# A change to a kernel

A Trainium2 kernel in Tile for eight cores. Each change is traced through the code before it is run; then its result is given, and at the end why.

## The inputs

From the reference program:

~~~python
D_MODEL = 1024
BATCH = 1
SEQ = 256
DEPTH = 2
CHUNK = 64
N_EVEN = (DEPTH + 1) // 2
N_ODD = DEPTH // 2
CONV_DIM = D_MODEL // 2
SHORT_CONV_K = 3
HGRN_WIDTH = D_MODEL // 2
HGRN_HEAD_DIM = 128
HGRN_HEADS = HGRN_WIDTH // HGRN_HEAD_DIM
IN_SPLITS = [CONV_DIM, 2 * CONV_DIM, 3 * CONV_DIM,
             3 * CONV_DIM + HGRN_WIDTH, 3 * CONV_DIM + 2 * HGRN_WIDTH,
             3 * CONV_DIM + 3 * HGRN_WIDTH]
IN_PROJ_DIM = 3 * CONV_DIM + 4 * HGRN_WIDTH
CONF_K = 31
D_FF = 2816
N_EXPERTS = 8
TOP_K = 2
D_FF_EXPERT = 3584
EPS = 1e-6
kernel_name = "hybrid_shortconv_hgrn2_conformer_moe"
_drawn_inputs = setup_float32
def setup_float32(seed: int = 0) -> dict:
    key = jax.random.key(0)
    ks = jax.random.split(key, 32)
    D = D_MODEL
    nrm = lambda k, shape, fan_in: jax.random.normal(k, shape, jnp.float32) * (fan_in ** -0.5)
    gain = lambda k, shape: 1.0 + 0.02 * jax.random.normal(k, shape, jnp.float32)
    small = lambda k, shape: 0.01 * jax.random.normal(k, shape, jnp.float32)
    return {
        'x': jax.random.normal(ks[0], (BATCH, SEQ, D), jnp.float32),
        'ev_norm_mix': gain(ks[1], (N_EVEN, D)),
        'ev_w_in': nrm(ks[2], (N_EVEN, D, IN_PROJ_DIM), D),
        'ev_conv_w': nrm(ks[3], (N_EVEN, SHORT_CONV_K, CONV_DIM), SHORT_CONV_K),
        'hgrn_lower_bounds': 0.1 * jax.random.normal(ks[4], (DEPTH + 1, HGRN_WIDTH), jnp.float32),
        'ev_gnorm': gain(ks[5], (N_EVEN, HGRN_HEAD_DIM)),
        'ev_w_out': nrm(ks[6], (N_EVEN, D, D), D),
        'ev_norm_ffn': gain(ks[7], (N_EVEN, D)),
        'ev_ffn_w1': nrm(ks[8], (N_EVEN, D, D_FF), D),
        'ev_ffn_w3': nrm(ks[9], (N_EVEN, D, D_FF), D),
        'ev_ffn_w2': nrm(ks[10], (N_EVEN, D_FF, D), D_FF),
        'od_norm_mix': gain(ks[11], (N_ODD, D)),
        'od_w_pw1': nrm(ks[12], (N_ODD, D, 2 * D), D),
        'od_b_pw1': small(ks[13], (N_ODD, 2 * D)),
        'od_w_dw': nrm(ks[14], (N_ODD, CONF_K, D), CONF_K),
        'od_b_dw': small(ks[15], (N_ODD, D)),
        'od_ln_g': gain(ks[16], (N_ODD, D)),
        'od_ln_b': small(ks[17], (N_ODD, D)),
        'od_w_pw2': nrm(ks[18], (N_ODD, D, D), D),
        'od_b_pw2': small(ks[19], (N_ODD, D)),
        'od_norm_ffn': gain(ks[20], (N_ODD, D)),
        'od_router': nrm(ks[21], (N_ODD, D, N_EXPERTS), D),
        'od_moe_w1': nrm(ks[22], (N_ODD, N_EXPERTS, D, D_FF_EXPERT), D),
        'od_moe_w3': nrm(ks[23], (N_ODD, N_EXPERTS, D, D_FF_EXPERT), D),
        'od_moe_w2': nrm(ks[24], (N_ODD, N_EXPERTS, D_FF_EXPERT, D), D_FF_EXPERT),
        'final_norm': gain(ks[25], (D,)),
    }
def setup_float32(seed=0):
    import zlib
    import numpy as np
    out = dict(_drawn_inputs(seed))
    spreads = {}
    factors = {'ev_norm_ffn': 2.796,
     'od_b_pw1': 26.824,
     'od_b_dw': 3.247,
     'od_ln_b': 38.491,
     'od_b_pw2': 5.549,
     'od_norm_ffn': 2.941,
     'final_norm': 22.2,
     'od_ln_g': 2.863,
     'ev_gnorm': 2.939}
    for name, (base, spread) in spreads.items():
        noise = np.random.default_rng([zlib.crc32(name.encode()), seed]).standard_normal(out[name].shape)
        drawn = base * np.exp(spread * noise) if base else spread * noise
        out[name] = __import__('jax').numpy.asarray(drawn.astype(out[name].dtype))
    for name, factor in factors.items():
        out[name] = (out[name] * factor).astype(out[name].dtype)
    return out
def setup_inputs():
    return {k: jnp.asarray(v).astype(jnp.bfloat16) for k, v in setup_float32(0).items()}
~~~

## The kernel

This version passes the check below. Lines that stand in the diff are not repeated here, as marked.

~~~python
from concourse import mybir
import concourse.bass as bass
S8 = ("core_a", "core_b", "hbm")
F32 = mybir.dt.float32
F16 = mybir.dt.float16
BF16 = mybir.dt.bfloat16
I32 = mybir.dt.int32
AF = mybir.ActivationFunctionType
OP = mybir.AluOpType
EPS = 1e-6
def input_shard_spec():
    return {
        "ev_w_out": (None, None, S8),
        "ev_ffn_w1": (None, None, S8),
        "ev_ffn_w3": (None, None, S8),
        "ev_ffn_w2": (None, S8, None),
        "od_moe_w1": (None, S8, None, None),
        "od_moe_w3": (None, S8, None, None),
        "od_moe_w2": (None, S8, None, None),
    }
def kernel(tc, ins, outs):
    nc = tc.nc
    G = [list(range(8))]
    V, A, P, T, SP = nc.vector, nc.scalar, nc.gpsimd, nc.tensor, nc.sync
    pid = nc.partition_id()
    head = pid // 2
# ... lines 27 to 59 stand in the diff
            A.activation(out, tmp, AF.Exp, scale=-0.5)
        def sigm(out, z, tmp, scale=1.0, negbias=0.0):
# ... lines 62 to 126 stand in the diff
                for t in range(2):
# ... lines 128 to 134 stand in the diff
            for k in range(8):
                mm(p[:, 0:256], w[:, k, :], xg[:, k, :], k == 0, k == 7)
            return p
        pf = proj(wf, "pf")
        pss = bank("pss")
        for k in range(8):
            mm(pss[:, 0:256], ones[:], sq[:, k, :], k == 0, k == 7)
# ... lines 142 to 149 stand in the diff
        for t in range(2):
            for k in range(8):
# ... lines 152 to 185 stand in the diff
        Ac = et("Ac", (128, 3))
        V.tensor_tensor(out=Ac[:].unsqueeze(2), in0=bb4[:, 1:4, 31:32], in1=bb4[:, 0:3, 31:32], op=OP.subtract)
        A.activation(Ac[:], Ac[:], AF.Exp)
        E1 = et("E1")
        E2 = et("E2")
        D1f = D1[:].rearrange("p c l -> p (c l)")
        A.activation(E2[:], D1f, AF.Exp, scale=-1.0)
        A.activation(E1[:], D1f, AF.Exp)
        qn = et("qn")
        V.tensor_tensor(out=qn[:], in0=pq[:, 0:256], in1=Rb, op=OP.mult)
        kt = et("kt")
        V.tensor_tensor(out=kt[:], in0=kk_[:], in1=E2[:], op=OP.mult)
        qt = et("qt")
        V.tensor_tensor(out=qt[:], in0=qn[:], in1=E1[:], op=OP.mult)
        vs = et("vs", (128, 2, 128))
        vz = et("vz", (128, 2, 2, 128))
        V.memset(vz[:], 0.0)
        for t in range(2):
            V.tensor_scalar_mul(vs[:, t, :], pvv[:, t * 128:t * 128 + 128], R[:, 256 + t:257 + t])
            for h in range(2):
                V.tensor_copy(vz[64 * h:64 * h + 64, t, h, :], vs[64 * h:64 * h + 64, t, :])
        pkt = bank("pkt")
        for t in range(2):
            T.transpose(pkt[:, t * 128:t * 128 + 128], kt[:, t * 128:t * 128 + 128], identf[:])
        kT = et("kT", (128, 2, 128))
        A.activation(kT[:].rearrange("p t d -> p (t d)"), pkt[:, 0:256], AF.Copy)
        psc = bank("psc")
        for c in range(4):
            t, h = c // 2, c % 2
            mm(psc[64 * h:64 * h + 64, t * 64:t * 64 + 64], kt[:, 64 * c:64 * c + 64], qt[:, 64 * c:64 * c + 64], True, True)
        sm = et("sm", (128, 2, 128))
        V.memset(sm[:], 0.0)
        for h in range(2):
            V.copy_predicated(out=sm[64 * h:64 * h + 64, :, 64 * h:64 * h + 64], mask=mask[64 * h:64 * h + 64], data=psc[64 * h:64 * h + 64, 0:128].rearrange("p (a b) -> p a b", a=2))
        pu = bank("pu")
        mm(pu[:, 0:256], kT[:, 0, :], vz[:, 0].rearrange("p h e -> p (h e)"), True, True)
        mm(pu[:, 256:384], kT[:, 1, :], vz[:, 1, 0, :], True, True)
        Sp = et("Sp", (128, 3, 128))
        V.tensor_scalar_mul(Sp[:, 0, :], pu[:, 0:128], Ac[:, 0:1])
        SA = et("SA", (128, 2, 128))
        for c in (1, 2):
            V.tensor_scalar_mul(SA[:, c - 1, :], Sp[:, c - 1, :], Ac[:, c:c + 1])
            V.scalar_tensor_tensor(out=Sp[:, c, :], in0=pu[:, c * 128:c * 128 + 128], scalar=Ac[:, c:c + 1], in1=SA[:, c - 1, :], op0=OP.mult, op1=OP.add)
        po = bank("po")
        for t in range(2):
            mm(po[:, 128 * t:128 * t + 128], vs[:, t, :], sm[:, t, :], True, False, skip_group_check=True)
            for c in (2 * t, 2 * t + 1):
                if c:
                    mm(po[:, 64 * c:64 * c + 64], Sp[:, c - 1, :], qt[:, 64 * c:64 * c + 64], False, c == 2 * t + 1, skip_group_check=True)
        osq = et("osq", dt=BF16)
        A.activation(osq[:], po[:, 0:256], AF.Square)
        pso = bank("pso")
        mm(pso[:, 0:256], ones[:], osq[:], True, True)
        Ro = et("Ro")
        Rot = et("Rot")
        rstd(Ro[:], pso[:, 0:256], 128, Rot[:])
        yT = et("yT", dt=F16)
        zbg = et("zbg")
        V.tensor_tensor(out=zbg[:], in0=pbg[:, 0:256], in1=Rb, op=OP.mult)
        sgg = et("sgg")
# ... lines 246 to 252 stand in the diff
        R2 = et("R2")
        V.tensor_tensor(out=R2[0:64, :], in0=Rb[0:64, :], in1=Rb[0:64, :], op=OP.mult)
        ax2 = et("ax2")
        V.tensor_tensor(out=ax2[0:64, :], in0=pac[0:64, 0:256], in1=R2[0:64, :], op=OP.mult)
        cx = et("cx", (128, 258))
        V.memset(cx[0:64, 0:2], 0.0)
# ... lines 259 to 291 stand in the diff
        for r in range(8):
            mm(ph[:, 0:256], wo[:, r, :], Yg[:, r, :], False, r == 7, skip_group_check=True)
        h1s = et("h1s", dt=F16)
# ... lines 295 to 362 stand in the diff
        up = et("up", (128, 286), F16)
        V.memset(up[:, 0:30], 0.0)
        V.scalar_tensor_tensor(out=up[:, 30:286], in0=zc[:, 0, :], scalar=VT[:, 96:97], in1=sc_[:], op0=OP.add, op1=OP.mult)
        pcv = bank("pcv")
        for j in range(31):
# ... lines 368 to 391 stand in the diff
        Rl = et("Rl", (128, 32))
        Rlt = et("Rlt", (128, 32))
        rstd(Rl[:], pvr[:, 0:32], 1024, Rlt[:])
        zn = et("zn", (128, 8, 32))
        V.tensor_tensor(out=zn[:], in0=xc[:], in1=b32(VT[:, 24:32]), op=OP.mult)
# ... lines 397 to 424 stand in the diff
        lg = et("lg", (32, 8))
        V.tensor_copy(lg[:], pl[0:32, 0:8])
        m8 = et("m8", (32, 8))
        V.max(out=m8[:], in_=lg[:])
        le = et("le", (32, 8))
        V.tensor_scalar(out=le[:], in0=lg[:], scalar1=m8[:, 0:1], scalar2=None, op0=OP.subtract)
        A.activation(le[:], le[:], AF.Exp)
        gs = et("gs", (32, 8))
# ... lines 433 to 484 stand in the diff
        hf = et("hf", (128, 8, 32))
        V.tensor_tensor(out=hf[:].rearrange("p m t -> p (m t)"), in0=pfin[:, 0:256], in1=h3[:].rearrange("p m t -> p (m t)"), op=OP.add)
        sqf = et("sqf", (128, 8, 32), BF16)
        A.activation(sqf[:], hf[:], AF.Square)
        pfs = colsum(sqf, "pfs")
        Rn = et("Rn", (128, 32))
        Rnt = et("Rnt", (128, 32))
        rstd(Rn[:], pfs[:, 0:32], 1024, Rnt[:])
# ... lines 493 to 499 stand in the diff
                T.transpose(pT[0:32, m * 128:m * 128 + 128], of[:, 4 * j + m, :], identf[:])
            if j == 0:
# ... lines 502 to 508 stand in the diff
~~~

## The check

Each version is built for the chip and then run in the instruction-level simulator with its race detector on. The run must end, and the outputs must be finite and agree with the reference within bounds. A version can fail by a data race, a semaphore race, a deadlock, NaN or inf, wrong values, a read of memory that it has not written, or a refusal by the build. The simulator fills memory that was never written with NaN and refuses most reads of bytes that still belong to an earlier tile. Tile gives a tile its slot at its first write; tiles of one tag take their slots in the order in which the code first writes them, while other ready work may be reordered; a deadlock over slots is found when the kernel is built.

## Change 1, to the kernel above

~~~diff
--- before.py
+++ after.py
@@ -27,33 +27,64 @@
     def mm(out, lhsT, rhs, start, stop, **kw):
         T.matmul(out, lhsT=lhsT, rhs=rhs, start=start, stop=stop, **kw)
     with (
-        tc.sbuf_pool(name="cst", bufs=1) as cst,
-        tc.sbuf_pool(name="keep", bufs=1) as kp,
-        tc.sbuf_pool(name="work", bufs=2) as wk,
-        tc.sbuf_pool(name="wts", bufs=1) as wp,
+        tc.sbuf_pool(name="sb", bufs=1) as sb,
         tc.psum_pool(name="ps", bufs=8) as pp,
     ):
+        class Region:
+            def __init__(self, base, size):
+                self.base, self.size, self.cur = base, size, 0
+            def at(self, off, size):
+                return Region(self.base + off, size)
+            def __call__(self, shape, dt, name):
+                n = 1
+                for d in shape[1:]:
+                    n *= d
+                n = (n * mybir.dt.size(dt) + 31) // 32 * 32
+                assert self.cur + n <= self.size, (name, self.cur, n, self.size)
+                t = sb.tile(list(shape), dt, name=name, offset=self.base + self.cur)
+                self.cur += n
+                return t
+        rA = Region(0, 16 * 7168)
+        rB = Region(16 * 7168, 57344)
+        rH = Region(172032, 16384)
+        rK = Region(188416, 212800 - 188416)
+        KT = 7168
+        rS1 = rA.at(7 * KT, 9 * KT)
+        rF, rC = rA.at(14 * KT, KT), rA.at(15 * KT, KT)
+        q0, q1, q2, q3 = (rB.at(14336 * i, 14336) for i in range(4))
+        home = {}
+        for reg, names in (
+            (q0, "w13 wo xo"), (q1, "w2f pw1 Yg"), (q2, "dg Pf uT"), (q3, "H1 sqh Pr up cv Cg"),
+            (rF, "zz0 zz1 st ss pr"), (rC, "Rh Rht zc sc_ tc_"),
+            (rK, "wr wrb yT h1s h1o h2s H2 nbg iota ltri"),
+            (rH, "pw2"),
+        ):
+            for n in names.split():
+                home[n] = reg
+        cur = [rS1]
+        def AL(shape, dt, name):
+            return home.get(name, cur[0])(shape, dt, name)
         def bank(name, dt=F32):
             return pp.tile([128, 512 if dt == F32 else 1024], dt, tag="b", name=name)
         A.preload_act_table_set("natural_log_exp_and_others")
-        identf = cst.tile([128, 128], F32, name="identf")
+        identf = rK([128, 128], F32, "identf")
         P.memset(identf[:], 1.0)
         P.affine_select(out=identf[:], in_=identf[:], pattern=[[1, 128]], compare_op=OP.is_equal, fill=0.0, base=0, channel_multiplier=-1)
-        identb = cst.tile([128, 128], BF16, name="identb")
+        identb = rK([128, 128], BF16, "identb")
         V.tensor_copy(identb[:], identf[:])
-        ident16 = cst.tile([128, 128], F16, name="ident16")
+        ident16 = rK([128, 128], F16, "ident16")
         V.tensor_copy(ident16[:], identf[:])
-        ones = cst.tile([128, 128], BF16, name="ones")
+        ones = rK([128, 128], BF16, "ones")
         V.memset(ones[:], 1.0)
-        onesf = cst.tile([128, 256], F32, name="onesf")
+        onesf = AL([128, 256], F32, "onesf")
         V.memset(onesf[:], 1.0)
-        epst = cst.tile([128, 1], F32, name="epst")
+        epst = rK([128, 1], F32, "epst")
         V.memset(epst[:], EPS)
-        maskf = cst.tile([128, 2, 64], F32, name="maskf")
+        maskf = AL([128, 2, 64], F32, "maskf")
         P.memset(maskf[:], 1.0)
         for h in range(2):
             P.affine_select(out=maskf[64 * h:64 * h + 64], in_=maskf[64 * h:64 * h + 64], pattern=[[0, 2], [1, 64]], compare_op=OP.is_ge, fill=0.0, base=0, channel_multiplier=-1)
-        mask = cst.tile([128, 2, 64], I32, name="mask")
+        mask = AL([128, 2, 64], I32, "mask")
         V.tensor_copy(mask[:], maskf[:])
         def rstd(out, ss, n, tmp):
             A.activation(tmp, ss, AF.Ln, bias=epst[0:tmp.shape[0], :], scale=1.0 / n)
@@ -62,65 +93,82 @@
             A.activation(tmp, z, AF.Exp, scale=-scale, bias=negbias)
             A.activation(tmp, tmp, AF.Ln, bias=1.0)
             A.activation(out, tmp, AF.Exp, scale=-1.0)
-        def phase(name):
-            cm = tc.sbuf_pool(name=name, bufs=1, reuse_waits="tile")
-            return cm, cm.__enter__()
-        phc, ep = phase("ph1")
-        xt = ep.tile([128, 2, 1024], BF16, name="xt")
+        xt = AL([128, 2, 1024], BF16, "xt")
         for t in range(2):
             SP.dma_start(out=xt[:, t, :], in_=ins["x"][0, 128 * t:128 * t + 128, :])
-        Vr = cst.tile([128, 128], BF16, name="Vr")
+        Vr = rK([128, 128], BF16, "Vr")
         V.memset(Vr[:], 0.0)
-        for i, n in enumerate(["ev_norm_mix", "ev_norm_ffn", "od_norm_mix", "od_ln_g", "od_ln_b", "od_b_pw2", "od_norm_ffn"]):
-            A.dma_start(out=Vr[8 * i:8 * i + 8, :], in_=ins[n][0].rearrange("(k p) -> k p", p=128))
-        A.dma_start(out=Vr[56:64, :], in_=ins["final_norm"][:].rearrange("(k p) -> k p", p=128))
-        A.dma_start(out=Vr[64:95, :], in_=ins["od_w_dw"][0, :, bass.ds(pid * 128, 128)])
-        A.dma_start(out=Vr[95:96, :], in_=ins["od_b_dw"][:, bass.ds(pid * 128, 128)])
-        A.dma_start(out=Vr[96:97, :], in_=ins["od_b_pw1"][:, bass.ds(pid * 128, 128)])
-        A.dma_start(out=Vr[97:98, :], in_=ins["od_b_pw1"][:, bass.ds(pid * 128 + 1024, 128)])
+        A.dma_start(out=Vr[0:8, :], in_=ins["ev_norm_mix"][0].rearrange("(k p) -> k p", p=128))
         A.dma_start(out=Vr[98:101, :], in_=ins["hgrn_lower_bounds"][:, bass.ds(head * 128, 128)])
         A.dma_start(out=Vr[101:102, 64:128], in_=ins["ev_gnorm"][:, bass.ds((pid % 2) * 64, 64)])
         A.dma_start(out=Vr[102:105, 0:64], in_=ins["ev_conv_w"][0, :, bass.ds(pid * 64, 64)])
+        Vq = rK([128, 128], BF16, "Vq")
+        V.memset(Vq[:], 0.0)
         win = ins["ev_w_in"][0]
         def wload(t, off, n):
             SP.dma_start(out=t, in_=win[:, bass.ds(off, n)].rearrange("(k p) n -> p k n", p=128))
-        wf = ep.tile([128, 8, 128], BF16, name="wf")
+        wf = AL([128, 8, 128], BF16, "wf")
         wload(wf[:], head * 128 + 2048, 128)
-        wq = ep.tile([128, 8, 128], BF16, name="wq")
+        wq = AL([128, 8, 128], BF16, "wq")
         wload(wq[:], head * 128 + 1536, 128)
-        wi = ep.tile([128, 8, 128], BF16, name="wi")
+        wi = AL([128, 8, 128], BF16, "wi")
         wload(wi[:, :, 0:64], pid * 64 + 2624 - (pid % 2) * 128, 64)
         wload(wi[:, :, 64:128], pid * 64 + 2560, 64)
-        wac = ep.tile([128, 8, 128], BF16, name="wac")
+        wac = AL([128, 8, 128], BF16, "wac")
         wload(wac[:, :, 0:64], pid * 64, 64)
         wload(wac[:, :, 64:128], pid * 64 + 1024, 64)
-        wbg = ep.tile([128, 8, 128], BF16, name="wbg")
+        wbg = AL([128, 8, 128], BF16, "wbg")
         wload(wbg[:, :, 0:64], pid * 64 + 512, 64)
         wload(wbg[:, :, 64:128], pid * 64 + 3072, 64)
-        xo = wp.tile([128, 2, 128], BF16, name="xo")
-        SP.dma_start(out=xo[:], in_=ins["x"][0, :, bass.ds(pid * 128, 128)].rearrange("(t p) n -> p t n", p=128))
-        wo = wp.tile([128, 8, 128], BF16, name="wo")
+        for i, n in enumerate(["ev_norm_ffn", "od_norm_mix", "od_ln_g", "od_ln_b", "od_b_pw2", "od_norm_ffn"]):
+            SP.dma_start(out=Vq[8 * i + 8:8 * i + 16, :], in_=ins[n][0].rearrange("(k p) -> k p", p=128))
+        SP.dma_start(out=Vq[56:64, :], in_=ins["final_norm"][:].rearrange("(k p) -> k p", p=128))
+        SP.dma_start(out=Vq[64:95, :], in_=ins["od_w_dw"][0, :, bass.ds(pid * 128, 128)])
+        SP.dma_start(out=Vq[95:96, :], in_=ins["od_b_dw"][:, bass.ds(pid * 128, 128)])
+        SP.dma_start(out=Vq[96:97, :], in_=ins["od_b_pw1"][:, bass.ds(pid * 128, 128)])
+        SP.dma_start(out=Vq[97:98, :], in_=ins["od_b_pw1"][:, bass.ds(pid * 128 + 1024, 128)])
+        bulk = []
+        def bload(out, in_):
+            d = SP.dma_start(out=out, in_=in_)
+            if len(bulk) >= 3:
+                tc.add_manual_dep(d.ins, bulk[-3].ins.name, mybir.DependencyInfo(mybir.DependencyClass.Sync, mybir.DependencyReason.DATA), reason="bulk window")
+            bulk.append(d)
+        xo = AL([128, 2, 128], BF16, "xo")
+        bload(xo[:], ins["x"][0, :, bass.ds(pid * 128, 128)].rearrange("(t p) n -> p t n", p=128))
+        wo = AL([128, 8, 128], BF16, "wo")
         for h in range(2):
-            SP.dma_start(out=wo[64 * h:64 * h + 64], in_=ins["ev_w_out"][0, 512 * h:512 * h + 512, :].rearrange("(r p) n -> p r n", p=64))
-        w13 = wp.tile([128, 8, 2, 352], BF16, name="w13")
+            bload(wo[64 * h:64 * h + 64], ins["ev_w_out"][0, 512 * h:512 * h + 512, :].rearrange("(r p) n -> p r n", p=64))
+        w13 = AL([128, 8, 2, 352], BF16, "w13")
         for j, n in enumerate(["ev_ffn_w1", "ev_ffn_w3"]):
-            SP.dma_start(out=w13[:, :, j, :], in_=ins[n][0].rearrange("(k p) n -> p k n", p=128))
-        w2f = wp.tile([128, 3, 1024], BF16, name="w2f")
-        SP.dma_start(out=w2f[:, 0:2, :], in_=ins["ev_ffn_w2"][0, 0:256, :].rearrange("(k p) n -> p k n", p=128))
-        SP.dma_start(out=w2f[0:96, 2, :], in_=ins["ev_ffn_w2"][0, 256:352, :])
-        pw1 = wp.tile([128, 8, 2, 128], BF16, name="pw1")
+            bload(w13[:, :, j, :], ins[n][0].rearrange("(k p) n -> p k n", p=128))
+        w2f = AL([128, 3, 1024], BF16, "w2f")
+        bload(w2f[:, 0:2, :], ins["ev_ffn_w2"][0, 0:256, :].rearrange("(k p) n -> p k n", p=128))
+        bload(w2f[0:96, 2, :], ins["ev_ffn_w2"][0, 256:352, :])
+        pw1 = AL([128, 8, 2, 128], BF16, "pw1")
         for j in range(2):
-            SP.dma_start(out=pw1[:, :, j, :], in_=ins["od_w_pw1"][0, :, bass.ds(pid * 128 + 1024 * j, 128)].rearrange("(k p) n -> p k n", p=128))
-        pw2 = wp.tile([128, 8, 1024], BF16, name="pw2")
-        SP.dma_start(out=pw2[:], in_=ins["od_w_pw2"][0].rearrange("(k p) n -> p k n", p=128))
-        wrb = wp.tile([128, 8, 8], BF16, name="wrb")
-        SP.dma_start(out=wrb[:], in_=ins["od_router"][0].rearrange("(k p) n -> p k n", p=128))
+            bload(pw1[:, :, j, :], ins["od_w_pw1"][0, :, bass.ds(pid * 128 + 1024 * j, 128)].rearrange("(k p) n -> p k n", p=128))
+        wrb = AL([128, 8, 8], BF16, "wrb")
+        bload(wrb[:], ins["od_router"][0].rearrange("(k p) n -> p k n", p=128))
+        W1 = [None] * 8
+        W3 = [None] * 8
+        def wtile(k, which):
+            (W1 if which == 0 else W3)[k] = t = rA.at((8 * which + k) * KT, KT)([128, 3584], BF16, f"wm{which}{k}")
+            src = ins["od_moe_w3" if which else "od_moe_w1"][0, 0]
+            for h in range(2):
+                bload(t[:, 1792 * h:1792 * h + 1792], src[128 * k:128 * k + 128, 1792 * h:1792 * h + 1792])
+        for k in range(4):
+            wtile(k, 0)
+        pw2 = AL([128, 8, 1024], BF16, "pw2")
+        for h in range(4):
+            bload(pw2[:, 2 * h:2 * h + 2, :], ins["od_w_pw2"][0, 256 * h:256 * h + 256, :].rearrange("(k p) n -> p k n", p=128))
+        for k in range(4, 7):
+            wtile(k, 0)
         pv = bank("pv", BF16)
         T.transpose(pv[:, 0:128], Vr[:], identb[:])
-        VT = cst.tile([128, 128], F32, name="VT")
-        V.tensor_copy(VT[:], pv[:, 0:128])
-        xg = ep.tile([128, 8, 256], F16, name="xg")
-        sq = ep.tile([128, 8, 256], BF16, name="sq")
+        VS = rK([128, 128], F32, "VS")
+        V.tensor_copy(VS[:], pv[:, 0:128])
+        xg = AL([128, 8, 256], F16, "xg")
+        sq = AL([128, 8, 256], BF16, "sq")
         for kb in range(2):
             pt = bank("pt", BF16)
             for kk in range(4):
@@ -128,7 +176,7 @@
                     T.transpose(pt[:, kk * 256 + t * 128:kk * 256 + t * 128 + 128], xt[:, t, (kb * 4 + kk) * 128:(kb * 4 + kk) * 128 + 128], identb[:])
             for kk in range(4):
                 k = kb * 4 + kk
-                V.tensor_scalar_mul(xg[:, k, :], pt[:, kk * 256:kk * 256 + 256], VT[:, k:k + 1])
+                V.tensor_scalar_mul(xg[:, k, :], pt[:, kk * 256:kk * 256 + 256], VS[:, k:k + 1])
             A.activation(sq[:, kb * 4:kb * 4 + 4, :].rearrange("p k t -> p (k t)"), pt[:], AF.Square)
         def proj(w, name):
             p = bank(name)
@@ -142,8 +190,8 @@
         for t in range(2):
             for k in range(8):
                 mm(pss[:, 256 + t:257 + t], sq[:, k, t * 128:t * 128 + 128], ones[:, 0:1], k == 0, k == 7)
-        R = ep.tile([128, 258], F32, name="R")
-        Rtmp = ep.tile([128, 258], F32, name="Rtmp")
+        R = AL([128, 258], F32, "R")
+        Rtmp = AL([128, 258], F32, "Rtmp")
         rstd(R[:], pss[:, 0:258], 1024, Rtmp[:])
         pq = proj(wq, "pq")
         pvv = bank("pvv")
@@ -152,34 +200,34 @@
                 mm(pvv[:, t * 128:t * 128 + 128], xg[:, k, t * 128:t * 128 + 128], wi[:, k, :], k == 0, k == 7)
         pac = proj(wac, "pac")
         pbg = proj(wbg, "pbg")
-        lbm = cst.tile([128, 1], F32, name="lbm")
-        V.tensor_tensor(out=lbm[:], in0=VT[:, 98:99], in1=VT[:, 99:100], op=OP.max)
-        V.tensor_tensor(out=lbm[:], in0=lbm[:], in1=VT[:, 100:101], op=OP.max)
-        lbe = cst.tile([128, 3], F32, name="lbe")
-        V.tensor_scalar(out=lbe[:], in0=VT[:, 98:101], scalar1=lbm[:], scalar2=None, op0=OP.subtract)
-        lbs = cst.tile([128, 1], F32, name="lbs")
+        lbm = rK([128, 1], F32, "lbm")
+        V.tensor_tensor(out=lbm[:], in0=VS[:, 98:99], in1=VS[:, 99:100], op=OP.max)
+        V.tensor_tensor(out=lbm[:], in0=lbm[:], in1=VS[:, 100:101], op=OP.max)
+        lbe = rK([128, 3], F32, "lbe")
+        V.tensor_scalar(out=lbe[:], in0=VS[:, 98:101], scalar1=lbm[:], scalar2=None, op0=OP.subtract)
+        lbs = rK([128, 1], F32, "lbs")
         A.activation(lbe[:], lbe[:], AF.Exp, accum_out=lbs[:])
         V.reciprocal(lbs[:], lbs[:])
-        lb = cst.tile([128, 1], F32, name="lb")
+        lb = rK([128, 1], F32, "lb")
         V.tensor_tensor(out=lb[:], in0=lbe[:, 0:1], in1=lbs[:], op=OP.mult)
-        oml = cst.tile([128, 1], F32, name="oml")
+        oml = rK([128, 1], F32, "oml")
         V.tensor_scalar(out=oml[:], in0=lb[:], scalar1=-1.0, scalar2=1.0, op0=OP.mult, op1=OP.add)
+        noml = rK([128, 1], F32, "noml")
+        V.tensor_scalar(out=noml[:], in0=lb[:], scalar1=1.0, scalar2=None, op0=OP.subtract)
         def et(name, shape=(128, 256), dt=F32):
-            return ep.tile(list(shape), dt, name=name)
+            return AL(shape, dt, name)
         Rb = R[:, 0:256]
         zf = et("zf")
         V.tensor_tensor(out=zf[:], in0=pf[:, 0:256], in1=Rb, op=OP.mult)
         tf = et("tf")
         sg = et("sg")
         sigm(sg[:], zf[:], tf[:])
-        fg = et("fg")
-        V.tensor_scalar(out=fg[:], in0=sg[:], scalar1=oml[:], scalar2=lb[:], op0=OP.mult, op1=OP.add)
         lf = et("lf")
-        A.activation(lf[:], fg[:], AF.Ln)
+        A.activation(lf[:], sg[:], AF.Ln, scale=oml[:], bias=lb[:])
         bb = et("bb")
         V.tensor_tensor_scan(bb[:], onesf[:], lf[:], 0.0, op0=OP.mult, op1=OP.add)
         kk_ = et("kk_")
-        V.tensor_scalar(out=kk_[:], in0=fg[:], scalar1=-1.0, scalar2=1.0, op0=OP.mult, op1=OP.add)
+        V.tensor_scalar(out=kk_[:], in0=sg[:], scalar1=noml[:], scalar2=oml[:], op0=OP.mult, op1=OP.add)
         bb4 = bb[:].rearrange("p (c l) -> p c l", l=64)
         D1 = et("D1", (128, 4, 64))
         V.tensor_tensor(out=D1[:], in0=bb4, in1=bb4[:, :, 31:32].broadcast_to([128, 4, 64]), op=OP.subtract)
@@ -246,7 +294,7 @@
         gt_ = et("gt_")
         sigm(sgg[64:128, :], zbg[64:128, :], gt_[64:128, :])
         wg = et("wg")
-        V.scalar_tensor_tensor(out=wg[64:128, :], in0=zbg[64:128, :], scalar=VT[64:128, 101:102], in1=sgg[64:128, :], op0=OP.mult, op1=OP.mult)
+        V.scalar_tensor_tensor(out=wg[64:128, :], in0=zbg[64:128, :], scalar=VS[64:128, 101:102], in1=sgg[64:128, :], op0=OP.mult, op1=OP.mult)
         orn = et("orn")
         V.tensor_tensor(out=orn[64:128, :], in0=po[64:128, 0:256], in1=Ro[64:128, :], op=OP.mult)
         V.tensor_tensor(out=yT[64:128, :], in0=orn[64:128, :], in1=wg[64:128, :], op=OP.mult)
@@ -259,33 +307,42 @@
         V.tensor_tensor(out=cx[0:64, 2:258], in0=ax2[0:64, :], in1=pac[64:128, 0:256], op=OP.mult)
         cva = et("cva")
         cvb = et("cvb")
-        V.tensor_scalar_mul(cva[0:64, :], cx[0:64, 2:258], VT[0:64, 104:105])
-        V.scalar_tensor_tensor(out=cvb[0:64, :], in0=cx[0:64, 1:257], scalar=VT[0:64, 103:104], in1=cva[0:64, :], op0=OP.mult, op1=OP.add)
-        V.scalar_tensor_tensor(out=cva[0:64, :], in0=cx[0:64, 0:256], scalar=VT[0:64, 102:103], in1=cvb[0:64, :], op0=OP.mult, op1=OP.add)
-        V.tensor_tensor(out=yT[0:64, :], in0=cva[0:64, :], in1=zbg[0:64, :], op=OP.mult)
-        def allgather(dst, src, pat="R p f -> S p R f"):
+        V.tensor_scalar_mul(cva[0:64, :], cx[0:64, 2:258], VS[0:64, 104:105])
+        V.scalar_tensor_tensor(out=cvb[0:64, :], in0=cx[0:64, 1:257], scalar=VS[0:64, 103:104], in1=cva[0:64, :], op0=OP.mult, op1=OP.add)
+        V.scalar_tensor_tensor(out=cva[0:64, :], in0=cx[0:64, 0:256], scalar=VS[0:64, 102:103], in1=cvb[0:64, :], op0=OP.mult, op1=OP.add)
+        last_y = V.tensor_tensor(out=yT[0:64, :], in0=cva[0:64, :], in1=zbg[0:64, :], op=OP.mult)
+        pv2 = bank("pv2", BF16)
+        T.transpose(pv2[:, 0:128], Vq[:], identb[:])
+        VT = rK([128, 128], F32, "VT")
+        A.activation(VT[:], pv2[:, 0:128], AF.Copy)
+        nbg = rK([128, 1], F32, "nbg")
+        P.tensor_scalar_mul(nbg[:], VT[:, 97:98], -1.0)
+        dg = AL([128, 31, 128], BF16, "dg")
+        for j in range(31):
+            P.tensor_scalar_mul(dg[:, j, :], identb[:], VT[:, 64 + j:65 + j])
+        for k in range(8):
+            P.tensor_scalar_mul(pw1[:, k].rearrange("p j n -> p (j n)").bitcast(F16), pw1[:, k].rearrange("p j n -> p (j n)"), VT[:, 16 + k:17 + k])
+        iota = AL([128, 256], F16, "iota")
+        P.iota(iota[:], pattern=[[1, 256]], base=0, channel_multiplier=0, allow_small_or_imprecise_dtypes=True)
+        ltri = AL([128, 128], BF16, "ltri")
+        P.memset(ltri[:], 1.0)
+        P.affine_select(out=ltri[:], in_=ltri[:], pattern=[[1, 128]], compare_op=OP.is_gt, fill=0.0, base=0, channel_multiplier=-1)
+        def allgather(dst, src, pat="R p f -> S p R f", sizes=None):
             with tc.collective(replica_groups=G, shared_outs=[dst], sems=1) as cc:
-                inc = cc.remote_dma_broadcast_einops(dst, src, remote_sem=cc.sems[0], repeat=pat)
+                inc = cc.remote_dma_broadcast_einops(dst, src, remote_sem=cc.sems[0], repeat=pat, sizes=sizes)
                 cc.wait_inc(cc.sems[0], inc, acquire=[dst])
         def alltoall(dst, src):
             with tc.collective(replica_groups=G, shared_outs=[dst], sems=1) as cc:
                 inc = cc.remote_dma_broadcast_einops(dst, src, remote_sem=cc.sems[0], rearrange="R p S c -> S p R c")
                 cc.wait_inc(cc.sems[0], inc, acquire=[dst])
-        for k in range(8):
-            V.tensor_scalar_mul(w13[:, k].rearrange("p j n -> p (j n)").bitcast(F16), w13[:, k].rearrange("p j n -> p (j n)"), VT[:, 8 + k:9 + k])
-        for k in range(8):
-            V.tensor_scalar_mul(pw1[:, k].rearrange("p j n -> p (j n)").bitcast(F16), pw1[:, k].rearrange("p j n -> p (j n)"), VT[:, 16 + k:17 + k])
-        dg = wp.tile([128, 31, 128], BF16, name="dg")
-        for j in range(31):
-            V.tensor_scalar_mul(dg[:, j, :], identb[:], VT[:, 64 + j:65 + j])
-        wr = wp.tile([128, 8, 8], F32, name="wr")
-        V.tensor_copy(wr[:], wrb[:])
-        yTk = kp.tile([128, 256], F16, name="yTk")
-        V.tensor_copy(yTk[:], yT[:])
-        phc.__exit__(None, None, None)
-        phc, ep = phase("ph2")
-        Yg = ep.tile([128, 8, 256], F16, name="Yg")
-        allgather(Yg[:], yTk[:])
+        cur[0] = None
+        Yg = AL([128, 8, 256], F16, "Yg")
+        allgather(Yg[:], yT[:])
+        with tc.issue_after(last_y.ins):
+            for k in range(8):
+                V.tensor_scalar_mul(w13[:, k].rearrange("p j n -> p (j n)").bitcast(F16), w13[:, k].rearrange("p j n -> p (j n)"), VT[:, 8 + k:9 + k])
+            wr = AL([128, 8, 8], F32, "wr")
+            V.tensor_copy(wr[:], wrb[:])
         ph = bank("ph")
         for t in range(2):
             mm(ph[:, t * 128:t * 128 + 128], xo[:, t, :], identb[:], t == 0, False, skip_group_check=True)
@@ -295,68 +352,67 @@
         V.tensor_copy(h1s[:], ph[:, 0:256])
         h1o = et("h1o")
         A.activation(h1o[:], ph[:, 0:256], AF.Copy)
-        def stats(H, name):
-            s = ep.tile([128, 8, 256], BF16, name="sqh" + name)
-            A.activation(s[:, 0:4, :], H[:, 0:4, :], AF.Square)
-            V.tensor_tensor(out=s[:, 4:8, :], in0=H[:, 4:8, :], in1=H[:, 4:8, :], op=OP.mult)
-            p = bank("pst" + name)
+        for k in range(7, 8):
+            wtile(k, 0)
+        for k in range(0, 6):
+            wtile(k, 1)
+        sqh = AL([128, 8, 256], BF16, "sqh")
+        Rh, Rht = et("Rh"), et("Rht")
+        def stats(H):
+            A.activation(sqh[:, 0:4, :], H[:, 0:4, :], AF.Square)
+            V.tensor_tensor(out=sqh[:, 4:8, :], in0=H[:, 4:8, :], in1=H[:, 4:8, :], op=OP.mult)
+            p = bank("pst")
             for k in range(8):
-                mm(p[:, 0:256], ones[:], s[:, k, :], k == 0, k == 7)
-            r = et("Rh" + name)
-            rt = et("Rht" + name)
-            rstd(r[:], p[:, 0:256], 1024, rt[:])
-            return r
-        H1 = ep.tile([128, 8, 256], F16, name="H1")
+                mm(p[:, 0:256], ones[:], sqh[:, k, :], k == 0, k == 7)
+            rstd(Rh[:], p[:, 0:256], 1024, Rht[:])
+        H1 = AL([128, 8, 256], F16, "H1")
         allgather(H1[:], h1s[:])
-        uT = ep.tile([128, 3, 256], F16, name="uT")
-        Rf = None
+        uT = AL([128, 3, 256], F16, "uT")
         MT = [(0, 128), (128, 128), (256, 96)]
-        pzs = []
+        zzs = [AL([128, 2, 256], F32, f"zz{i}") for i in range(2)]
+        st, ss, pr = et("st"), et("ss"), et("pr")
         for mi, (m0, ms) in enumerate(MT):
             pz = bank("pz")
             for j in range(2):
                 for k in range(8):
                     mm(pz[0:ms, j * 256:j * 256 + 256], w13[:, k, j, m0:m0 + ms].bitcast(F16), H1[:, k, :], k == 0, k == 7)
-            if Rf is None:
-                Rf = stats(H1, "f")
-            zz = wk.tile([128, 2, 256], F32, name="zz")
-            V.tensor_tensor(out=zz[0:ms], in0=pz[0:ms, :].rearrange("p (j t) -> p j t", j=2), in1=Rf[0:ms, :].unsqueeze(1).broadcast_to([ms, 2, 256]), op=OP.mult)
-            st = wk.tile([128, 256], F32, name="st")
-            ss = wk.tile([128, 256], F32, name="ss")
+            if mi == 0:
+                stats(H1)
+            zz = zzs[mi % 2]
+            V.tensor_tensor(out=zz[0:ms], in0=pz[0:ms, :].rearrange("p (j t) -> p j t", j=2), in1=Rh[0:ms, :].unsqueeze(1).broadcast_to([ms, 2, 256]), op=OP.mult)
             sigm(ss[0:ms, :], zz[0:ms, 0, :], st[0:ms, :])
-            pr = wk.tile([128, 256], F32, name="pr")
             V.tensor_tensor(out=pr[0:ms, :], in0=zz[0:ms, 0, :], in1=zz[0:ms, 1, :], op=OP.mult)
             V.tensor_tensor(out=uT[0:ms, mi, :], in0=pr[0:ms, :], in1=ss[0:ms, :], op=OP.mult)
-        Pf = ep.tile([128, 8, 256], F16, name="Pf")
+        wtile(6, 1)
+        Pf = AL([128, 8, 256], F16, "Pf")
         for j in range(4):
             pp2 = bank("pp2")
-            for d in range(2):
-                D = 2 * j + d
+            for dd in range(2):
+                D = 2 * j + dd
                 for mi, (m0, ms) in enumerate(MT):
-                    mm(pp2[:, d * 256:d * 256 + 256], w2f[0:ms, mi, D * 128:D * 128 + 128], uT[0:ms, mi, :], mi == 0, mi == 2)
+                    mm(pp2[:, dd * 256:dd * 256 + 256], w2f[0:ms, mi, D * 128:D * 128 + 128], uT[0:ms, mi, :], mi == 0, mi == 2)
             o_ = Pf[:, 2 * j:2 * j + 2, :].rearrange("p d t -> p (d t)")
             if j % 2 == 0:
                 V.tensor_copy(o_, pp2[:])
             else:
                 A.activation(o_, pp2[:], AF.Copy)
-        Pr = ep.tile([128, 8, 256], F16, name="Pr")
+        Pr = AL([128, 8, 256], F16, "Pr")
         alltoall(Pr[:], Pf[:])
         ph2 = bank("ph2")
         for r in range(8):
             mm(ph2[:, 0:256], ident16[:], Pr[:, r, :], r == 0, r == 7)
         h2s = et("h2s", dt=F16)
         V.tensor_tensor(out=h2s[:], in0=ph2[:, 0:256], in1=h1o[:], op=OP.add)
-        H2 = ep.tile([128, 8, 256], F16, name="H2")
+        H2off = rK.cur
+        H2 = AL([128, 8, 256], F16, "H2")
         allgather(H2[:], h2s[:])
         pz = bank("pzc")
         for j in range(2):
             for k in range(8):
                 mm(pz[:, j * 256:j * 256 + 256], pw1[:, k, j, :].bitcast(F16), H2[:, k, :], k == 0, k == 7)
-        Rc = stats(H2, "c")
+        stats(H2)
         zc = et("zc", (128, 2, 256))
-        V.tensor_tensor(out=zc[:], in0=pz[:].rearrange("p (j t) -> p j t", j=2), in1=Rc[:].unsqueeze(1).broadcast_to([128, 2, 256]), op=OP.mult)
-        nbg = cst.tile([128, 1], F32, name="nbg")
-        V.tensor_scalar_mul(nbg[:], VT[:, 97:98], -1.0)
+        V.tensor_tensor(out=zc[:], in0=pz[:].rearrange("p (j t) -> p j t", j=2), in1=Rh[:].unsqueeze(1).broadcast_to([128, 2, 256]), op=OP.mult)
         sc_ = et("sc_")
         tc_ = et("tc_")
         sigm(sc_[:], zc[:, 1, :], tc_[:], negbias=nbg[:])
@@ -368,24 +424,43 @@
             mm(pcv[:, 0:256], dg[:, j, :], up[:, j:j + 256], j == 0, j == 30)
         cv = et("cv", dt=F16)
         V.tensor_scalar(out=cv[:], in0=pcv[:, 0:256], scalar1=VT[:, 95:96], scalar2=None, op0=OP.add)
-        Cg = ep.tile([128, 8, 32], F16, name="Cg")
+        Cg = AL([128, 8, 32], F16, "Cg")
         alltoall(Cg[:], cv[:].rearrange("p (s c) -> p s c", s=8))
-        h2b = kp.tile([128, 8, 32], F32, name="h2b") if True else et("h2b", (128, 8, 32))
+        wtile(7, 1)
+        W2 = [None] * 28
+        w2src = ins["od_moe_w2"][0, 0]
+        def w2quarter(i):
+            t = rB.at(14336 * i, 14336)([128, 7, 1024], BF16, f"wm2{i}")
+            for a, n in ((0, 2), (2, 2), (4, 2), (6, 1)):
+                f = 7 * i + a
+                bload(t[:, a:a + n, :], w2src[128 * f:128 * f + 128 * n, :].rearrange("(k p) n -> p k n", p=128))
+            for a in range(7):
+                W2[7 * i + a] = t[:, a, :]
+        for i in range(3):
+            w2quarter(i)
+        h2b = rK([128, 8, 32], F32, "h2b")
         V.tensor_tensor(out=h2b[:], in0=H2[:, :, bass.ds(pid * 32, 32)], in1=VT[:, 40:48].unsqueeze(2).broadcast_to([128, 8, 32]), op=OP.add)
-        def colsum(src, name, w=None):
+        h3 = rK([128, 8, 32], F32, "h3")
+        Xs = rK([32, 1040], BF16, "Xs")
+        Xtoff = rK.cur
+        Xt = rK([128, 2, 1040], BF16, "Xt")
+        cur[0] = rK.at(rK.cur, rK.size - rK.cur)
+        def colsum(src, name):
             p = bank(name)
             for k in range(8):
-                mm(p[:, 0:32], ones[:] if w is None else w, src[:, k, :], k == 0, k == 7)
+                mm(p[:, 0:32], ones[:], src[:, k, :], k == 0, k == 7)
             return p
         def b8(ap):
             return ap.unsqueeze(1).broadcast_to([128, 8, 32])
         def b32(ap):
             return ap.unsqueeze(2).broadcast_to([128, 8, 32])
         pmu = colsum(Cg, "pmu")
+        Tmp0 = rK.cur + cur[0].cur
         mu = et("mu", (128, 32))
         V.tensor_scalar_mul(mu[:], pmu[:, 0:32], 1.0 / 1024)
         xc = et("xc", (128, 8, 32))
         V.tensor_tensor(out=xc[:], in0=Cg[:], in1=b8(mu[:]), op=OP.subtract)
+        w2quarter(3)
         sqc = et("sqc", (128, 8, 32), BF16)
         A.activation(sqc[:], xc[:], AF.Square)
         pvr = colsum(sqc, "pvr")
@@ -397,28 +472,28 @@
         V.tensor_tensor(out=zn[:], in0=zn[:], in1=b8(Rl[:]), op=OP.mult)
         V.tensor_tensor(out=zn[:], in0=zn[:], in1=b32(VT[:, 32:40]), op=OP.add)
         sl = et("sl", (128, 8, 32))
-        slt = et("slt", (128, 8, 32))
-        sigm(sl[:], zn[:], slt[:])
+        sigm(sl[:], zn[:], xc[:])
         zl = et("zl", (128, 8, 32), F16)
         V.tensor_tensor(out=zl[:], in0=zn[:], in1=sl[:], op=OP.mult)
         pp3 = bank("pp3")
         for m in range(8):
             for r in range(8):
                 mm(pp3[:, m * 32:m * 32 + 32], pw2[:, r, m * 128:m * 128 + 128], zl[:, r, :], r == 0, r == 7)
-        h3 = kp.tile([128, 8, 32], F32, name="h3")
         V.tensor_tensor(out=h3[:].rearrange("p m t -> p (m t)"), in0=pp3[:, 0:256], in1=h2b[:].rearrange("p m t -> p (m t)"), op=OP.add)
-        sq3 = et("sq3", (128, 8, 32), BF16)
-        A.activation(sq3[:], h3[:], AF.Square)
-        p3 = colsum(sq3, "p3")
-        R3 = et("R3", (128, 32))
-        R3t = et("R3t", (128, 32))
-        rstd(R3[:], p3[:, 0:32], 1024, R3t[:])
-        hg = et("hg", (128, 8, 32))
+        A.activation(sqc[:], h3[:], AF.Square)
+        p3 = colsum(sqc, "p3")
+        rstd(Rl[:], p3[:, 0:32], 1024, Rlt[:])
+        hg, hn = xc, sl
         V.tensor_tensor(out=hg[:], in0=h3[:], in1=b32(VT[:, 48:56]), op=OP.mult)
-        hn = et("hn", (128, 8, 32))
-        V.tensor_tensor(out=hn[:], in0=hg[:], in1=b8(R3[:]), op=OP.mult)
-        hs = et("hs", (128, 8, 32), BF16)
-        V.tensor_copy(hs[:], hn[:])
+        V.tensor_tensor(out=hn[:], in0=hg[:], in1=b8(Rl[:]), op=OP.mult)
+        for j in range(2):
+            pT = bank("pTx")
+            for m in range(4):
+                T.transpose(pT[0:32, m * 128:m * 128 + 128], hn[:, 4 * j + m, :], identf[:])
+            if j == 0:
+                V.tensor_copy(Xs[:, 0:512], pT[0:32, :])
+            else:
+                A.activation(Xs[:, 512:1024], pT[0:32, :], AF.Copy)
         pl = bank("pl")
         for k in range(8):
             mm(pl[0:32, 0:8], hn[:, k, :], wr[:, k, :], k == 0, k == 7)
@@ -433,52 +508,102 @@
         gsum = et("gsum", (32, 1))
         V.scalar_tensor_tensor(out=gs[:], in0=lg[:], scalar=m8[:, 1:2], in1=le[:], op0=OP.is_ge, op1=OP.mult, accum_out=gsum[:])
         V.reciprocal(gsum[:], gsum[:])
-        V.tensor_scalar_mul(gs[:], gs[:], gsum[:])
-        gd = et("gd", (32, 8, 32), F16)
-        V.tensor_tensor(out=gd[:], in0=identf[0:32, 0:32].unsqueeze(1).broadcast_to([32, 8, 32]), in1=gs[:].unsqueeze(2).broadcast_to([32, 8, 32]), op=OP.mult)
-        pg = bank("pg")
-        mm(pg[:, 0:256], ones[0:32, :], gd[:].rearrange("p e t -> p (e t)"), True, True)
-        gb = et("gb", (128, 8, 32), F16)
-        V.tensor_copy(gb[:].rearrange("p e t -> p (e t)"), pg[:, 0:256])
-        X = kp.tile([128, 8, 8, 32], BF16, name="X")
-        GB = kp.tile([128, 8, 32], F16, name="GB")
-        allgather(X[:].rearrange("p r k t -> p r (k t)"), hs[:].rearrange("p k t -> p (k t)"))
-        alltoall(GB[:], gb[:])
+        V.tensor_scalar_mul(Xs[:, 1024:1040].bitcast(F32), gs[:], gsum[:])
+        allgather(Xt[:], Xs[:], "R (p t) c -> S (R p) t c", sizes={"p": 16, "t": 2})
         A.preload_act_table_set("silu_and_others")
-        phc.__exit__(None, None, None)
-        w1 = ins["od_moe_w1"][0, 0]
-        w3 = ins["od_moe_w3"][0, 0]
-        w2 = ins["od_moe_w2"][0, 0]
-        with tc.sbuf_pool(name="moe", bufs=1) as mp:
-            hT = mp.tile([128, 28, 256], BF16, name="hT")
+        gate = et("gate", (128, 2))
+        V.tensor_copy(gate[:].unsqueeze(2), Xt[:, :, 1024:1040].bitcast(F32)[:, :, bass.ds(pid, 1)])
+        sel = et("sel", (128, 2))
+        V.tensor_scalar(out=sel[:], in0=gate[:], scalar1=0.0, scalar2=None, op0=OP.is_gt)
+        s2 = et("s2", (128, 1), BF16)
+        V.tensor_tensor(out=s2[:], in0=sel[:, 0:1], in1=sel[:, 1:2], op=OP.add)
+        pn = bank("pn")
+        mm(pn[:, 0:1], ltri[:], s2[:], True, True)
+        mm(pn[0:1, 2:3], ones[:, 0:1], s2[:], True, True)
+        cnt = et("cnt", (1, 1), I32)
+        V.tensor_scalar(out=cnt[:], in0=pn[0:1, 2:3], scalar1=1.0, scalar2=None, op0=OP.max)
+        reg = T.value_load(cnt[0:1, 0:1], min_val=1, max_val=256)
+        msh = T.move_shape([T.shape_register(0)], [[(1, reg)]])
+        pos = et("pos", (128, 2))
+        V.tensor_scalar(out=pos[:, 0:1], in0=pn[:, 0:1], scalar1=1.0, scalar2=None, op0=OP.add)
+        V.tensor_tensor(out=pos[:, 1:2], in0=pos[:, 0:1], in1=sel[:, 0:1], op=OP.add)
+        V.tensor_tensor(out=pos[:], in0=pos[:], in1=sel[:], op=OP.mult)
+        V.tensor_scalar(out=pos[:], in0=pos[:], scalar1=1.0, scalar2=None, op0=OP.subtract)
+        cur[0] = rK.at(Tmp0, 5120)
+        Pm = AL([128, 2, 256], BF16, "Pm")
+        Pg = AL([128, 2, 256], BF16, "Pg")
+        for t in range(2):
+            V.tensor_scalar(out=Pm[:, t, :], in0=iota[:], scalar1=pos[:, t:t + 1], scalar2=None, op0=OP.is_equal)
+        XeT = rK.at(H2off, 4096)([128, 8, 256], BF16, "XeT")
+        for j in range(4):
+            px = bank("px")
+            for kk in range(2):
+                k = 2 * j + kk
+                for t in range(2):
+                    mm(px[:, kk * 256:kk * 256 + 256], Xt[:, t, k * 128:k * 128 + 128], Pm[:, t, :], t == 0, t == 1)
+            o_ = XeT[:, 2 * j:2 * j + 2, :].rearrange("p k n -> p (k n)")
+            if j % 2 == 0:
+                V.tensor_copy(o_, px[:])
+            else:
+                A.activation(o_, px[:], AF.Copy)
+        for t in range(2):
+            V.tensor_scalar(out=Pg[:, t, :], in0=iota[:], scalar1=pos[:, t:t + 1], scalar2=gate[:, t:t + 1], op0=OP.is_equal, op1=OP.mult)
+        PgT = AL([128, 2, 128, 2], BF16, "PgT")
+        for j in range(2):
+            pgt = bank("pgt", BF16)
+            for t in range(2):
+                T.transpose(pgt[:, t * 128:t * 128 + 128], Pg[:, t, j * 128:j * 128 + 128], identb[:])
+            V.tensor_copy(PgT[:, j].rearrange("p q t -> p t q"), pgt[:, 0:256].rearrange("p (t q) -> p t q", t=2))
+        sreg = T.shape_register(0)
+        def dyn(ap):
+            return ap.shape_from_register(sreg)
+        rH2 = rH.at(0, 14336)
+        hT = rH2([128, 28, 256], BF16, "hT")
+        sl1 = [AL([128, 256], BF16, f"sl1{i}") for i in range(2)]
+        with tc.issue_after(msh.ins):
             for f in range(28):
-                if f % 4 == 0:
-                    w1t = wk.tile([128, 8, 512], BF16, name="w1t")
-                    SP.dma_start(out=w1t[:], in_=w1[:, f * 128:f * 128 + 512].rearrange("(k p) n -> p k n", p=128))
-                    w3t = wk.tile([128, 8, 512], BF16, name="w3t")
-                    SP.dma_start(out=w3t[:], in_=w3[:, f * 128:f * 128 + 512].rearrange("(k p) n -> p k n", p=128))
                 pz = bank("pzm")
-                c0 = (f % 4) * 128
-                for j, wt in enumerate((w1t, w3t)):
+                for j, W in enumerate((W1, W3)):
                     for k in range(8):
-                        mm(pz[:, j * 256:j * 256 + 256].rearrange("p (r t) -> p r t", r=8), wt[:, k, c0:c0 + 128], X[:, :, k, :], k == 0, k == 7)
-                sl1 = wk.tile([128, 256], BF16, name="sl1")
-                A.activation(sl1[:], pz[:, 0:256], AF.Silu)
-                V.tensor_tensor(out=hT[:, f, :], in0=sl1[:], in1=pz[:, 256:512], op=OP.mult)
+                        mm(dyn(pz[:, j * 256:j * 256 + 256]), W[k][:, f * 128:f * 128 + 128], dyn(XeT[:, k, :]), k == 0, k == 7)
+                A.activation(sl1[f % 2][:], pz[:, 0:256], AF.Silu)
+                V.tensor_tensor(out=hT[:, f, :], in0=sl1[f % 2][:], in1=pz[:, 256:512], op=OP.mult)
             acc = [bank(f"acc{j}") for j in range(4)]
             for f in range(28):
-                if f % 7 == 0:
-                    W2t = wk.tile([128, 7, 1024], BF16, name="W2t")
-                    SP.dma_start(out=W2t[:], in_=w2[f * 128:f * 128 + 896, :].rearrange("(k p) n -> p k n", p=128))
                 for m in range(8):
-                    mm(acc[m // 2][:, (m % 2) * 256:(m % 2) * 256 + 256], W2t[:, f % 7, m * 128:m * 128 + 128], hT[:, f, :], f == 0 and m % 2 == 0, f == 27, skip_group_check=True)
-            A.preload_act_table_set("natural_log_exp_and_others")
-            Ys = kp.tile([128, 8, 8, 32], BF16, name="Ys")
+                    mm(dyn(acc[m // 2][:, (m % 2) * 256:(m % 2) * 256 + 256]), W2[f][:, m * 128:m * 128 + 128], dyn(hT[:, f, :]), f == 0 and m % 2 == 0, f == 27, skip_group_check=True)
+        A.preload_act_table_set("natural_log_exp_and_others")
+        yE = rK.at(Xtoff, 4096)([128, 8, 256], BF16, "yE")
+        for j in range(4):
+            o_ = yE[:, 2 * j:2 * j + 2, :].rearrange("p k n -> p (k n)")
+            if j % 2 == 0:
+                V.tensor_copy(o_, acc[j][:])
+            else:
+                A.activation(o_, acc[j][:], AF.Copy)
+        yt = rA.at(0, KT)([128, 2, 1024], BF16, "yt")
+        for j in range(2):
+            py = bank("py", BF16)
             for m in range(8):
-                V.tensor_tensor(out=Ys[:, :, m, :], in0=acc[m // 2][:, (m % 2) * 256:(m % 2) * 256 + 256].rearrange("p (s t) -> p s t", s=8), in1=GB[:], op=OP.mult)
-        phc, ep = phase("ph3")
-        Yr = ep.tile([128, 8, 256], BF16, name="Yr")
+                T.transpose(py[:, m * 128:m * 128 + 128], yE[:, m, j * 128:j * 128 + 128], identb[:])
+            if j == 0:
+                V.tensor_copy(yt[:, j, :], py[:])
+            else:
+                A.activation(yt[:, j, :], py[:], AF.Copy)
+        Ys = rA.at(KT, KT)([128, 8, 8, 32], BF16, "Ys")
+        for jj in range(4):
+            pys = bank("pys")
+            for mm_ in range(2):
+                m = 2 * jj + mm_
+                for j in range(2):
+                    mm(pys[:, mm_ * 256:mm_ * 256 + 256], yt[:, j, m * 128:m * 128 + 128], PgT[:, j].rearrange("p q t -> p (q t)"), j == 0, j == 1)
+            i_ = pys[:].rearrange("p (m s t) -> p s m t", m=2, s=8)
+            if jj % 2 == 0:
+                V.tensor_copy(Ys[:, :, 2 * jj:2 * jj + 2, :], i_)
+            else:
+                A.activation(Ys[:, :, 2 * jj:2 * jj + 2, :], i_, AF.Copy)
+        Yr = rA.at(2 * KT, KT)([128, 8, 256], BF16, "Yr")
         alltoall(Yr[:], Ys[:].rearrange("p s m t -> p s (m t)"))
+        cur[0] = rA.at(3 * KT, 2 * KT)
         pfin = bank("pfin")
         for r in range(8):
             mm(pfin[:, 0:256], identb[:], Yr[:, r, :], r == 0, r == 7)
@@ -493,7 +618,7 @@
         V.tensor_tensor(out=hf[:], in0=hf[:], in1=b32(VT[:, 56:64]), op=OP.mult)
         of = et("of", (128, 8, 32))
         V.tensor_tensor(out=of[:], in0=hf[:], in1=b8(Rn[:]), op=OP.mult)
-        ot = ep.tile([32, 1024], BF16, name="ot")
+        ot = AL([32, 1024], BF16, "ot")
         for j in range(2):
             pT = bank("pT")
             for m in range(4):
@@ -502,7 +627,6 @@
                 V.tensor_copy(ot[:, 0:512], pT[0:32, :])
             else:
                 A.activation(ot[:, 512:1024], pT[0:32, :], AF.Copy)
-        og = ep.tile([32, 8, 1024], BF16, name="og")
+        og = rA.at(5 * KT, 3 * KT)([32, 8, 1024], BF16, "og")
         allgather(og[:], ot[:])
         SP.dma_start(out=outs[0][0].rearrange("(r p) n -> p r n", p=32), in_=og[:])
-        phc.__exit__(None, None, None)
~~~

### Trace

1. Hunks in order.
 - Pools `cst`, `keep`, `work`, `wts` become one pool `sb` with explicit `offset=` and `Region` cursors; PSUM keeps tag "b", 8 slots.
 - Vector parameters split into `Vr`/`VS` and `Vq`/`VT`; weight loads go through `bload`.
 - `fg` is removed; `lf` and `kk_` come from `sg`.
 - `VT`, `nbg`, `dg`, `pw1` scaling, `iota`, `ltri` move to Pool or ACT.
 - `yTk` goes; expert tiles `W1`, `W3`, `W2` are resident in rA and rB.
 - Router: `Xs`/`Xt` carry tokens and gates; a count goes into a PE shape register; the MoE runs on gathered columns through `dyn`.
 - Tail: `yE`, `yt`, `Ys`, `Yr`, `og` are put over dead expert tiles.

2. Does rS1 hold phase 1? Size 9*7168 = 64512. `onesf` 1024, `maskf` and `mask` 1024, `xt` 4096, five weights 10240, `xg` and `sq` 8192, `R` and `Rtmp` 2112: 26688. `zf` to `D1`, seven of 1024: 33856. `Ac` 32, `E1 E2 qn kt qt` 5120: 39008. `vs vz kT sm Sp SA` 7680: 46688. `osq` 512, `Ro Rot` 2048, `zbg sgg gt_ wg orn` 5120: 54368. `R2 ax2` 2048, `cx` 1056, `cva cvb` 2048: 59520. It fits.

3. Other regions. q0: 11264+2048+512 = 13824. q1: 6144+4096+4096 = 14336, exact. q2: 7936+4096+1536 = 13568. q3: 3*4096+576+512+512 = 13888. rF: 2*2048+3*1024 = 7168, exact. rC: 6144. rH: `pw2` 16384, exact. rK up to `Xt`: constants, vectors and `VT`/`nbg` 3072, `yT` 512, `iota` 512, `ltri` 256, `wr`/`wrb` 384, `h1s h1o h2s` 2048, `H2` 4096, `h2b h3` 2048, `Xs` 2080, `Xt` 4160 = 19168 of 24384. Temporaries from `mu` to `pos` take 4800, leaving room. The top, 212800, is below about 208 KiB.

4. Can an overlap deadlock or clobber? `wtile(k, 0)` for k 0..6 covers 0..7 KT, below rS1. `W1[7]` and `W3[0..5]` come after `h1o`, when the phase 1 readers have all been written. `wtile(6, 1)` follows the last `zz`/`pr` read; `wtile(7, 1)` follows `up`, the last reader of `zc` and `sc_`. `w2quarter(3)` follows `xc`, the last reader of `Cg`. Each later tile is written after the earlier one's last reader in code order, so no cycle.

5. Does `Pm` at `Tmp0` destroy `gate`, `sel` or `pos`? `mu` to `zl` take 4480, `lg` to `gsum` 160, so `gate` starts at 4640. `Pm Pg PgT sl1` take 4096. Disjoint. `XeT` replaces `H2`, last read by `h2b`; `yE` replaces `Xt`, last read by `px`.

6. `bload` waits on the third load back; every such edge points backwards. With `cur[0] = None`, the names used (`h1s`, `sqh`, `st`, `zc`, `up`, `cv`, `H2`, ...) are all in `home`. No failure there.

7. Arithmetic. `kk_` = sg*(lb-1)+(1-lb) equals 1-(lb+oml*sg). `VS` holds rows 0:8 and 98:105, exactly those phase 1 reads; `VT` holds 8:98, the rest. `Vr` and `Vq` are memset first, so the transposes read no unwritten row. Pool's new operands `dg`, `pw1`, `nbg` are all SBUF; the Trainium skill, in its PSUM page, bars Pool only from PSUM, and `VT` leaves PSUM by `A.activation`.

8. Routing order. `Xt[16r+p, t]` is token 32r+2p+t. `ltri` is 1 for column > partition, so `pn` is an exclusive count. A selected t=0 gets pn, t=1 gets pn+sel0, an unselected one -1, which `iota` never equals. `PgT` flattened as (q t) gives token order again. The values are consistent.

9. The count. `cnt` is this expert's number of selected tokens, between 1 and 256. With 256 tokens and two of eight experts each, 512 selections over eight cores average 64. `move_shape` puts it in shape register 0; `tc.issue_after(msh.ins)` puts the dynamic matmuls behind it on PE. What the builder requires of `move_shape` is not visible.

10. MoE loop, f=0, taking cnt = 64. `mm(dyn(pz[:, j * 256:j * 256 + 256]), ...)` writes columns 0..63 for j=0 and 256..319 for j=1. Then `A.activation(sl1[f % 2][:], pz[:, 0:256], AF.Silu)` reads 0..255, and the multiply reads `pz[:, 256:512]`. Who writes 64..255 and 320..511 under the name `pz`? No memset and no static matmul does. `start` at k == 0 clears bits, not data: the skill's PSUM page says unwritten bytes keep old data. Those bytes are an earlier tile's from the eight slots.

11. Is it harmless by design? Dead slots meet zero rows of `PgT`, so finite stale values would vanish at `pys`, and on bare memory the result could come out. The check, though, refuses most reads of bytes still belonging to an earlier tile. Could Tile's slot grant hand the whole bank to `pz` at its first write? That would give the slot without having written the columns; no line supplies a write. Middle trip f=14: the bank holds an earlier `pz`, whose upper columns again belong to a different tile. Last trip f=27: the same.

12. Downstream. `dyn(hT[:, f, :])` reads only 64 columns, so that is safe. `acc` is written at 64 columns per half, yet `V.tensor_copy(o_, acc[j][:])` reads all 512: the same fault again, later. `py` and `pys` are fully written. Tail: `yt`, `Ys`, `Yr`, `og` lie over W1 tiles whose reads precede; `og` takes 16384 of 21504.

13. Weighing. Space, overlap order and index arithmetic close. The partial write of `pz` against its full read stands on any schedule, on any core with count below 256. A pass needs the check to count the whole static pattern as written and the stale values to be finite. NaN from never-written bytes is less likely, since all eight banks have been used. The forecast is a refused read at the first Silu of the expert loop.

Verdict before the run: it reads memory that it has not written, or goes out of bounds (chance of passing: 30 in 100).

### Result

The version produced NaN or inf.

~~~text
concourse.bass_interp.WorkerFailure: Worker process crashed during simulation: 2 (exit code 1)
Worker 2 raised bass_rust.NonfiniteError: Xs_791 has 1 nan elements, 0.0030048076923076925%
~~~

## Trying a fix

Worker 2's message counts 1 NaN in `Xs_791`. `Xs` is 32 x 1040 = 33280 elements, and 1/33280 is the printed 0.0030048 percent. A real NaN gate would come through `gsum` and spoil all eight gates of its token, so a lone one points to a bit pattern. `V.tensor_scalar_mul(Xs[:, 1024:1040].bitcast(F32), gs[:], gsum[:])` stores eight fp32 gates in sixteen BF16 columns, and `allgather(Xt[:], Xs[:], ...)` likely checks them as BF16. The low half of an fp32 is arbitrary: about one in 256 has all exponent bits set, and a core sends 64 nonzero gates. A repair can send gates that are finite in the tile's dtype. BF16 gates serve, since `Pg` rounds the gate to BF16 anyway. Columns 1032:1040 then need zeros; the read of `Xt` must match.

~~~diff
--- before.py
+++ after.py
@@ -509,9 +509,10 @@
         V.scalar_tensor_tensor(out=gs[:], in0=lg[:], scalar=m8[:, 1:2], in1=le[:], op0=OP.is_ge, op1=OP.mult, accum_out=gsum[:])
         V.reciprocal(gsum[:], gsum[:])
-        V.tensor_scalar_mul(Xs[:, 1024:1040].bitcast(F32), gs[:], gsum[:])
+        V.memset(Xs[:, 1032:1040], 0.0)
+        V.tensor_scalar_mul(Xs[:, 1024:1032], gs[:], gsum[:])
         allgather(Xt[:], Xs[:], "R (p t) c -> S (R p) t c", sizes={"p": 16, "t": 2})
         A.preload_act_table_set("silu_and_others")
         gate = et("gate", (128, 2))
-        V.tensor_copy(gate[:].unsqueeze(2), Xt[:, :, 1024:1040].bitcast(F32)[:, :, bass.ds(pid, 1)])
+        V.tensor_copy(gate[:].unsqueeze(2), Xt[:, :, 1024:1032][:, :, bass.ds(pid, 1)])
         sel = et("sel", (128, 2))
         V.tensor_scalar(out=sel[:], in0=gate[:], scalar1=0.0, scalar2=None, op0=OP.is_gt)
~~~

Every sent element is now a finite BF16 value, and shapes, offsets and space totals stay as they were. Rounding keeps positive gates positive, so `sel` is unchanged, and `Pg` gets the same rounded value. The new copy reads BF16 at a register-held offset, as `H2` is read in FP16. The main risk is the partial write of `pz` and `acc` under full reads, which the earlier stop may have hidden; that leaves the outcome near even. Chance of passing: 54 in 100.

The patched version read memory that it had not written, or went out of bounds.

~~~text
concourse.bass_interp.WorkerFailure: Worker process crashed during simulation: 1 (exit code 1), 2 (exit code 1), 3 (exit code 1), 4 (exit code 1), 5 (exit code 1), 6 (exit code 1), 7 (exit code 1), 8 (exit code 1)
Worker 1 raised RuntimeError: Attempt to read data for psum tensor pzm_1026 (id: 43) accessed memory that's potentially conflicting with
- pst_710 (line 68, id: 27)
- pTx_922 (line 68, id: 34)
~~~

### A second try, on top of the first

The first fault, the gate bits in `Xs`, is gone: all eight workers now reach the expert loop, and the run shows what it hid. Worker 1's read of `pzm_1026` meets bytes of `pst_710` and `pTx_922`, earlier tiles of tag "b". This is the fault of steps 10 to 12: `dyn` writes only `cnt` columns of each half of `pz`, while the Silu and the multiply read 256 each. `acc`, written with `dyn` and copied whole, likely fails next. A repair can give every column a write in the same tile and keep the dynamic matmuls. Four `pzm` tiles, cleared once and used in turn, avoid a clear on each of 28 trips; with four cleared `acc` tiles they take eight banks. `hT` is written whole, and `pn` is read only where written.

~~~diff
--- before.py
+++ after.py
@@ -562,7 +562,10 @@
         hT = rH2([128, 28, 256], BF16, "hT")
         sl1 = [AL([128, 256], BF16, f"sl1{i}") for i in range(2)]
+        pzms = [bank(f"pzm{i}") for i in range(4)]
+        for b_ in pzms:
+            V.memset(b_[:], 0.0)
         with tc.issue_after(msh.ins):
             for f in range(28):
-                pz = bank("pzm")
+                pz = pzms[f % 4]
                 for j, W in enumerate((W1, W3)):
                     for k in range(8):
@@ -571,4 +574,6 @@
                 V.tensor_tensor(out=hT[:, f, :], in0=sl1[f % 2][:], in1=pz[:, 256:512], op=OP.mult)
             acc = [bank(f"acc{j}") for j in range(4)]
+            for b_ in acc:
+                V.memset(b_[:], 0.0)
             for f in range(28):
                 for m in range(8):
~~~

Each full read of `pz` and `acc` now falls on bytes that the tile's own memset or matmul wrote. Dead columns stay zero through Silu, `hT` and `acc`. Memsets leave the written-bits alone, and every group still begins with its `start`, so sums are unchanged. Four plus four banks fit the eight slots, and `yE` frees `acc` before later tiles need more. What remains is the unrun tail and the error bounds, so a pass is more likely than not. Chance of passing: 72 in 100.

The patched version passed the check.

The first run confirms the gate repair; the second, not made on a chip, the clears together. The patch removes both faults. The gate repair only satisfies the finiteness check, while the clears end the reads of stale columns, of which those of `acc` had to be finite to vanish against the zero rows of `PgT`. It gives up F32 gates in transit and leaves `pz` four banks, not eight; a clear per trip would also do. The `acc` clears were never tested alone. "all eight workers now reach the expert loop" is inferred: only Worker 1's error is printed. "every group still begins with its `start`" is false: odd `m` in `acc` begins without it. The sums still hold, because the even `m` before it has cleared the whole bank's written-bits.

## Why change 1 failed

Two rules decide. The simulator judges the finiteness of a tile that is sent whole, without a bitcast, by the tile's dtype, which is inferred from the message and borne out by the first try. It also refuses most reads of bytes that an earlier tile still owns, as the check states; a slot grant does not make the columns `pz`'s own. Before the change `GB` travelled as an F16 tile, and static matmuls wrote all 512 columns of `pz` and `acc`.

On a chip the transfer copies the bytes and `gate` reads them back as F32, so only the checker objects.

The trace in hindsight. The forecast missed the first stop: step 1 noted that "`Xs`/`Xt` carry tokens and gates", but no step examined the F32 bitcast inside a BF16 tile. Step 13 is false for this version in "a refused read at the first Silu of the expert loop": the run stopped earlier. Step 1 is also false in three details that do not bear on the failure: `yE` is put over `Xt` in rK, as step 5 says, and not over a dead expert tile; `iota` and `ltri` are new tiles that do not "move" from anywhere; and not all weight loads go through `bload`, since `wf`, `wq`, `wi`, `wac` and `wbg` still use `wload`.

The partly written `pz` of steps 10 and 11 was a real second fault, hidden by the first. The refused read after the first try answers the slot question that step 11 left open, and the patched version passes with the banks cleared. Whether `acc` alone would be refused, as step 12 says, was not tested. Step 9 rested on unseen builder rules for `move_shape`.

To carry over. When a change packs F32 values by bitcast into a BF16 tile that is then sent whole, check whether any 16-bit half can be a NaN or inf pattern in the tile's own dtype, since the simulator's finiteness check here judged it so. When a change makes writes dynamic in size, check that each static read still finds every column written in the same tile.
